# A change to a kernel

A Trainium2 kernel in raw Bass. Each change is traced through the code before it is run; then its result is given, and at the end why.

## The inputs

From the reference program:

~~~python
D_MODEL = 1024
BATCH = 1
SEQ = 256
DEPTH = 1
GRID_W = 64
N_DIFF_HEADS = 4
DIFF_HEAD_DIM = 64
DIFF_V_DIM = 2 * DIFF_HEAD_DIM
ROPE_THETA = 500000.0
ROPE_DIM = DIFF_HEAD_DIM // 4
Q_BLOCK = 128
N_NA_HEADS = 8
NA_HEAD_DIM = 64
NA_KR_MAX = 8
NA_KC = 16
A_QK_W = N_DIFF_HEADS * 2 * DIFF_HEAD_DIM
A_V_W = N_DIFF_HEADS * DIFF_V_DIM
B_W = N_NA_HEADS * NA_HEAD_DIM
IN_W = 2 * A_QK_W + A_V_W + 3 * B_W + 2 * D_MODEL
PEER_HEADS = 8
PEER_N_KEYS = 128
PEER_N_EXPERTS = PEER_N_KEYS * PEER_N_KEYS
PEER_QUERY_DIM = 256
PEER_TOPK = 16
PEER_TOKEN_BLOCK = 128
EPS = 1e-6
kernel_name = "hybrid_diffattn_natten_peer_block"
_drawn_inputs = setup_inputs
def setup_inputs(seed: int = 0) -> dict:
    key = jax.random.key(seed)
    ks = jax.random.split(key, 20)
    f32 = jnp.float32
    nrm = lambda k, shape, scale: jax.random.normal(k, shape, f32) * scale
    return {
        "x": nrm(ks[0], (BATCH, SEQ, D_MODEL), 1.0),
        "w_in": nrm(ks[1], (DEPTH, D_MODEL, IN_W), D_MODEL ** -0.5),
        "w_proj_a": nrm(ks[2], (DEPTH, A_V_W, D_MODEL), A_V_W ** -0.5),
        "w_proj_b": nrm(ks[3], (DEPTH, B_W, D_MODEL), B_W ** -0.5),
        "w_out": nrm(ks[4], (DEPTH, D_MODEL, D_MODEL), D_MODEL ** -0.5),
        "norm_mix": 1.0 + nrm(ks[5], (DEPTH, D_MODEL), 0.02),
        "norm_ffn": 1.0 + nrm(ks[6], (DEPTH, D_MODEL), 0.02),
        "norm_final": 1.0 + nrm(ks[7], (D_MODEL,), 0.02),
        "lambda_q1": nrm(ks[8], (DEPTH, DIFF_HEAD_DIM), 0.1),
        "lambda_k1": nrm(ks[9], (DEPTH, DIFF_HEAD_DIM), 0.1),
        "lambda_q2": nrm(ks[10], (DEPTH, DIFF_HEAD_DIM), 0.1),
        "lambda_k2": nrm(ks[11], (DEPTH, DIFF_HEAD_DIM), 0.1),
        "diff_subln": 1.0 + nrm(ks[12], (DEPTH, DIFF_V_DIM), 0.02),
        "na_rpb": nrm(ks[13], (DEPTH, N_NA_HEADS, 2 * NA_KR_MAX - 1, 2 * NA_KC - 1), 0.1),
        "peer_w_query": nrm(ks[14], (DEPTH, D_MODEL, PEER_HEADS * PEER_QUERY_DIM), D_MODEL ** -0.5),
        "peer_sub_keys": nrm(ks[15], (DEPTH, PEER_HEADS, 2, PEER_N_KEYS, PEER_QUERY_DIM // 2), (PEER_QUERY_DIM // 2) ** -0.5),
        "peer_u": nrm(ks[16], (DEPTH, PEER_N_EXPERTS, D_MODEL), D_MODEL ** -0.5),
        "peer_v": nrm(ks[17], (DEPTH, PEER_N_EXPERTS, D_MODEL), 0.5),
    }
def setup_inputs(seed=0):
    import zlib
    import numpy as np
    out = dict(_drawn_inputs(seed))
    spreads = {}
    factors = {'norm_final': 2.866, 'lambda_k1': 4.413, 'lambda_q2': 4.713}
    for name, (base, spread) in spreads.items():
        noise = np.random.default_rng([zlib.crc32(name.encode()), seed]).standard_normal(out[name].shape)
        drawn = base * np.exp(spread * noise) if base else spread * noise
        out[name] = __import__('jax').numpy.asarray(drawn.astype(out[name].dtype))
    for name, factor in factors.items():
        out[name] = (out[name] * factor).astype(out[name].dtype)
    return out
~~~

## The kernel

This version passes the check below. Parts that the changes do not touch are left out, as marked.

~~~python
from contextlib import ExitStack
import numpy as np
import concourse.bass as bass
from concourse import mybir
F32 = mybir.dt.float32
F32R = mybir.dt.float32r
BF16 = mybir.dt.bfloat16
U32 = mybir.dt.uint32
ALU = mybir.AluOpType
ACT = mybir.ActivationFunctionType
AX_X = mybir.AxisListType.X
P = 128
T = 256
TB = T // P
D = 1024
C = D // P
DH = 64
HA = 4
HB = 8
GRID_W, KC, KR_MAX = 64, 16, 8
ROWS = T // GRID_W
PH, NK, TOPK = 8, 128, 16
HP = PH * 2
EPS = 1e-6
LAM_INIT = 0.8 - 0.6 * float(np.exp(-0.0))
SCALE = DH ** -0.5
SINK = -3.0e38
MASKED = -1.0e30
T_QA, T_KA, T_VA = 0, HA, 2 * HA
T_QB = 3 * HA
T_KB, T_VB = T_QB + 4, T_QB + 8
T_GATE = T_QB + 12
T_PROJ = T_GATE + 16
T_OUT = T_PROJ + C
T_QUERY = T_OUT + C
T_U = T_QUERY + HP
NE_TILES = NK
T_V = T_U + NE_TILES
T_END = T_V + NE_TILES
RAW = 4
RING = 4
# ... lines 42 to 52 stand in the diff
def unit_slot(n):
# ... lines 54 to 59 stand in the diff
    return dve(t), len(same)
def build(nc, stream, vrows, const, cols, keys, bias, lamv, gfin, h1_dram, a_dram, out):
    with ExitStack() as top:
        def psum(name, shape):
            return top.enter_context(nc.psum_tensor(name, shape, F32))
        def sem(name):
            return top.enter_context(nc.semaphore(name))
# ... lines 67 to 79 stand in the diff
                vtok = sbs(mixer, "vtok", [P, TB, 8, P])
                biasm = sbs(mixer, "biasm", [P, TB, HB, T])
# ... lines 82 to 94 left out
            with ExitStack() as router:
# ... lines 96 to 109 left out
                eq = sbs(router, "eq", [P, PH * TOPK, TOPK])
# ... lines 111 to 123 stand in the diff
        with ExitStack() as uphase:
            xhi = sbs(uphase, "xhi", [P, C, T], F32R)
            xlo = sbs(uphase, "xlo", [P, C, T], F32R)
            routeT = sbs(uphase, "routeT", [P, 3, T])
# ... lines 128 to 141 stand in the diff
        pO = [psum("pO0", [P, 512]), psum("pO1", [P, 512])]
        pSS = psum("pSS", [P, 2, 512])
        pS = [pSS[:, 0, :], pSS[:, 1, :]]
        pT = [psum("pT0", [P, 512]), psum("pT1", [P, 512])]
# ... lines 146 to 152 stand in the diff
        lo_ready = sem("lo_ready")
        tile_done = sem("tile_done")
        evac_act = sem("evac_act")
        evac_dve = sem("evac_dve")
        dve_order = sem("dve_order")
        act_order = sem("act_order")
        squares = sem("squares")
        ssq_done = sem("ssq_done")
        meansq = sem("meansq")
        root = sem("root")
        normed = sem("normed")
        norm_hi = sem("norm_hi")
        norm_lo = sem("norm_lo")
# ... lines 166 to 170 left out
        bias_masked = sem("bias_masked")
# ... lines 172 to 192 left out
        h1_stored = sem("h1_stored")
        key_scores = sem("key_scores")
        sbank_taken = sem("sbank_taken")
        pick_max = sem("pick_max")
        pick_exp = sem("pick_exp")
# ... lines 198 to 200 left out
        onehot_ready = sem("onehot_ready")
        g_done = sem("g_done")
        gelu_done = sem("gelu_done")
        a_stored = [sem(f"a_stored{s}") for s in range(2)]
        a_landed = [sem(f"a_landed{s}") for s in range(4)]
        final_landed = sem("final_landed")
# ... lines 207 to 214 stand in the diff
        out_stored = sem("out_stored")
        block = top.enter_context(nc.Block())
# ... lines 217 to 239 stand in the diff
                    load(g * RAW + s, s, stream[bass.ds(g * RAW + s, 1)])
            sp.wait_ge(h1_taken, 4)
            sp.dma_start(h1_dram, h1tok[:]).then_inc(h1_stored, 16)
            with sp.Fori(T_U // RAW, T_V // RAW) as g:
                for s in range(RAW):
# ... lines 245 to 277 stand in the diff
                act.wait_ge(raw_landed[s], turn * 16)
                if isinstance(t, int) and t < RING:
# ... lines 280 to 312 stand in the diff
                    act.wait_ge(max_ready, n + 1)
# ... lines 314 to 325 left out
                if k in (T_GATE, T_GATE + 1, T_PROJ - 3, T_PROJ - 2):
                    j = {T_GATE: 0, T_GATE + 1: 1, T_PROJ - 3: 2, T_PROJ - 2: 3}[k]
                    act.wait_ge(y_full, j + 1)
                    half, b = j // 2, j % 2
                    act.activation(yhi[:, half * HA:(half + 1) * HA, b * P:(b + 1) * P], yf[:], ACT.Copy).then_inc(y_hi, 1)
            for k in range(T_PROJ, T_QUERY):
                hi_at(k + LEAD)
                if k < T_OUT:
# ... lines 334 to 349 stand in the diff
                if turns is not None:
                    act.wait_ge(a_stored[s2], turns)
                act.activation(ast[s2][:], pO[s2][:, 0:T], ACT.Gelu).then_inc(evac_act, 1)
            def store(i, s2, count):
                act.wait_ge(evac_act, count)
                act.dma_start(a_dram[bass.ds(i, 1)] if not isinstance(i, int) else a_dram[i], ast[s2][:]).then_inc(a_stored[s2], 16)
            base = evac_engine(T_U - 1)[1]
            for i in range(8):
                hi_at(T_U + i + LEAD)
                n = i
                act.wait_ge(key_scores, n + 1)
                b, q4 = n // 4, n % 4
# ... lines 362 to 391 stand in the diff
                act.activation(ghi[s % 2][:], wfull[s % 2][:], ACT.Copy).then_inc(ghi_ready, 1)
# ... lines 393 to 404 stand in the diff
            def link(ins):
                order[0] += 1
                ins.then_inc(dve_order, 1)
                dve.wait_ge(dve_order, order[0])
            def norm(k, gain0, full):
                dve.wait_ge(ssq_done, k)
# ... lines 411 to 426 stand in the diff
            dve.wait_ge(lam_exps, 1)
# ... lines 428 to 435 stand in the diff
                dve.wait_ge(probs_turned, n + 1)
# ... lines 437 to 462 left out
            for k in range(T_PROJ + 1):
# ... lines 464 to 467 left out
                    link(dve.tensor_tensor(rtmp[:, 0, :], qkT[:, k, :], K("cos"), ALU.mult))
                    dve.wait_ge(rot_done, k + 1)
                    link(dve.tensor_tensor(rtmp[:, 1, :], pM[k % 2][:, 0:T], K("sin"), ALU.mult))
# ... lines 471 to 485 left out
                for n in units_at(k, 0):
                    dve.wait_ge(scores_done, n + 1)
                    if n < UNITS_A:
                        link(dve.tensor_reduce(mx[:, n, :], pSS[:, :, 0:T], AX_X, ALU.max))
                        dve.tensor_scalar(nmx[:, n, :], mx[:, n, :], -SCALE, None, ALU.mult).then_inc(max_ready, 1)
# ... lines 491 to 497 stand in the diff
                                                 biasm[:, b, 2 * h:2 * h + 2, :], ALU.mult, ALU.add).then_inc(scores_taken, 1)
                        dve.wait_ge(scores_taken, n - UNITS_A + 1)
                        link(dve.tensor_reduce(mx[:, n, :], prob[:, n % 2, :, :], AX_X, ALU.max))
                        dve.tensor_scalar(nmx[:, n, :], mx[:, n, :], -1.0, None, ALU.mult).then_inc(max_ready, 1)
# ... lines 502 to 519 left out
            for k in range(T_PROJ, T_OUT):
# ... lines 521 to 530 left out
                dve.tensor_tensor(mlo[:, j, :], mfull[:, j % 2, :], mhi[:, j, :].bitcast(F32), ALU.subtract).then_inc(m_lo, 1)
                dve.wait_ge(m_lo, j + 1)
            for k in range(T_OUT, T_QUERY):
                j = k - T_OUT
                dve.wait_ge(tile_done, k + 1)
# ... lines 536 to 542 stand in the diff
                dve.tensor_copy(h1tok[:, b, q * 512:(q + 1) * 512], pT[j % 2][:]).then_inc(h1_taken, 1)
            def top16(vals, idx, src, work):
                link(dve.max(vals[:, 0:8], src))
                dve.max_index(idx[:, 0:8], vals[:, 0:8], src)
                link(dve.match_replace(work, vals[:, 0:8], src, SINK))
# ... lines 548 to 583 left out
            def one_hots(k, s):
                def row(a):
                    return routeT[:, a, bass.ds(k * GTOK, GTOK)].unsqueeze(2).to_broadcast([P, GTOK, P])
                io = iota[:].unsqueeze(1).to_broadcast([P, GTOK, P])
                dve.tensor_tensor(onehot[s][:, 1], row(1), io, ALU.is_equal).then_inc(dve_order, 1)
                dve.tensor_tensor(onehot[s][:, 0], row(0), io, ALU.is_equal).then_inc(dve_order, 1)
                dve.wait_ge(dve_order, k * 2 + (order[0] + 2))
# ... lines 591 to 607 stand in the diff
                dve.tensor_tensor(wfull[s % 2][:], aring[s][:], G[:, i, :] if isinstance(i, int) else G[:, bass.ds(i, 1), :], ALU.mult).then_inc(w_ready, 1)
            def low(i, s):
# ... lines 610 to 668 stand in the diff
                    pe.wait_ge(roped, k - 1)
                pe.matmul(pM[k % 2][:, 0:T], K("rot"), qkT[:, k, :], start=True, stop=True).then_inc(rot_done, 1)
# ... lines 671 to 724 left out
            def turn_y(j):
# ... lines 726 to 732 left out
                src = oA if half == 0 else oB
                last = None
# ... lines 735 to 751 stand in the diff
                    scores(n)
# ... lines 753 to 762 left out
            for k in range(T_PROJ, T_OUT):
                tile_wait(k)
                s = k % RING
                for half in range(2):
                    last = split_product(pO[k % 2][:, half * T:(half + 1) * T],
                                         [(whi[s][:, c, :], wlo[s][:, c, :], yhi[:, c, :], ylo[:, c, :]) for c in range(half * HA, (half + 1) * HA)])
                last.then_inc(tile_done, 1)
            pe.wait_ge(m_hi, C)
            pe.wait_ge(m_lo, C)
# ... lines 772 to 778 stand in the diff
                    pe.wait_ge(h1_taken, j - 1)
# ... lines 780 to 790 stand in the diff
            for i in range(8):
                b, q4 = i // 4, i % 4
                if i >= 2:
                    pe.wait_ge(sbank_taken, i - 1)
# ... lines 795 to 801 left out
            def u_tiles(start, stop, with_g):
                with pe.Fori(start // RING, stop // RING) as g:
                    for s in range(RING):
                        i = g * RING + s
                        pe.wait_ge(lo_ready, i + (T_U + 1))
# ... lines 807 to 814 stand in the diff
                            last.then_inc(g_done, 1)
            def turn_route(b):
                pe.wait_ge(routed, b + 1)
# ... lines 818 to 856 stand in the diff
    inv = (np.float32(500000.0) ** (-np.arange(0, rope, 2, dtype=np.float32) / np.float32(rope))).astype(np.float32)
    ang = (np.arange(T, dtype=np.float32)[:, None] * inv[None, :]).astype(np.float32)
    rot = np.zeros((P, P), np.float32)
    cos = np.ones((P, T), np.float32)
    sin = np.zeros((P, T), np.float32)
# ... lines 862 to 884 left out
    stream = np.concatenate([tiles(np.asarray(w_in)[0]), tiles(w_proj), tiles(np.asarray(w_out)[0]),
                             tiles(np.asarray(peer_w_query)[0]), tiles(np.asarray(peer_u)[0].T)], axis=0)
    vrows = np.asarray(peer_v)[0].reshape(NE_TILES, P, C, P)
    xT = np.asarray(x)[0].T.reshape(C, P, T).transpose(1, 0, 2)
    cols = np.concatenate([np.asarray(norm_mix)[0].reshape(C, P).T, np.asarray(norm_ffn)[0].reshape(C, P).T,
                           np.asarray(diff_subln)[0].reshape(P, 1)], axis=1)
    keys = np.asarray(peer_sub_keys)[0].reshape(HP, NK, P).transpose(2, 0, 1)
    tok = np.arange(T)
    dr = tok[None, :] // GRID_W - tok[:, None] // GRID_W + KR_MAX - 1
    dc = np.clip(tok[None, :] % GRID_W - tok[:, None] % GRID_W + KC - 1, 0, 2 * KC - 2)
    bias = np.asarray(na_rpb)[0][:, dr, dc].reshape(HB, TB, P, T).transpose(2, 1, 0, 3)
# ... lines 896 to 904 left out
    a_dram = nc.dram_tensor("a_scratch", (NE_TILES, P, T), F32).ap()
# ... lines 906 to 911 left out
~~~

## The check

Each version is built for the chip and then run in the instruction-level simulator with its race detector on. The run must end, and the outputs must be finite and agree with the reference within bounds. A version can fail by a data race, a semaphore race, a deadlock, NaN or inf, wrong values, a read of memory that it has not written, or a refusal by the build. The simulator fills memory that was never written with NaN and refuses most reads of bytes that still belong to an earlier tile. The race detector takes semaphore waits and drains, with what follows from them, as order. Queue order serves between TensorE's matmuls and transposes, except in the row-tile case below; on another engine it does not order a compute instruction's write after an earlier compute instruction's read, whatever the distance. It also counts as data races, when nothing orders them, two engines on one PSUM bank and 32-partition quadrant, reads included; two matmuls from different row tiles of one tiling mode into one bank and quadrant; and two Pool instructions in which different Q7 cores both read or both write the same 16 partitions, the cores being counted from each operand's start partition. A wait on an engine's compute instruction covers its earlier compute instructions. Most reads of SBUF or PSUM bytes last written under another tensor's name are refused, padding included.

## Change 1, to the kernel above

~~~diff
--- before.py
+++ after.py
@@ -42,11 +42,13 @@
 LEAD = 3
 UNITS_A, UNITS_B = 8, 8
 SLOT_A, SLOT_B = T_QB, T_GATE
-U_PLAIN = NE_TILES // 2
-GTOK = T // (NE_TILES - U_PLAIN)
+G_FIRST = 60
+GTOK = 4
+G_STEPS = T // GTOK
+G_END = G_FIRST + G_STEPS
 CONST = {}
 _at = 0
-for _name, _n in (("ident", P), ("iota", P), ("rot", P), ("ones", P), ("cos", T), ("sin", T), ("iota16", 16), ("mask", GRID_W)):
+for _name, _n in (("ident", P), ("iota", P), ("rot", P), ("cos", T), ("sin", T), ("iota16", 16), ("mask", GRID_W)):
     CONST[_name] = (_at, _at + _n)
     _at += _n
 N_CONST = _at
@@ -54,6 +56,12 @@
     return SLOT_A + n if n < UNITS_A else SLOT_B + n - UNITS_A
 def units_at(slot, lag):
     return [n for n in range(UNITS_A + UNITS_B) if unit_slot(n) + lag == slot]
+def token_pair(t):
+    return T_VA <= t < T_QB or T_VB <= t < T_GATE
+def bank_of(t):
+    return (t // 2) % 2 if token_pair(t) else t % 2
+def last_use(t):
+    return max((x for x in range(t) if bank_of(x) == bank_of(t)), default=None)
 def evac_engine(t):
     dve = lambda x: x < T_VA or T_PROJ <= x < T_QUERY
     same = [x for x in range(t + 1) if dve(x) == dve(t)]
@@ -67,13 +75,16 @@
         def sbs(stack, name, shape, dt=F32):
             return stack.enter_context(nc.sbuf_tensor(name, shape, dt))
         raw = [sbs(top, f"raw{s}", [P, C, P]) for s in range(RAW)]
-        whi = [sbs(top, f"whi{s}", [P, C, P], F32R) for s in range(RING)]
-        wlo = [sbs(top, f"wlo{s}", [P, C, P], F32R) for s in range(RING)]
+        whis = sbs(top, "whis", [P, RING, C, P], F32R)
+        wlos = sbs(top, "wlos", [P, RING, C, P], F32R)
+        whi = [whis[:, s] for s in range(RING)]
+        wlo = [wlos[:, s] for s in range(RING)]
         with ExitStack() as front:
             cst = sbs(front, "cst", [P, N_CONST])
             col = sbs(front, "col", [P, 2 * C + 1])
             xT = sbs(front, "xT", [P, C, T])
             rstd = sbs(front, "rstd", [P, T])
+            ones = sbs(front, "ones", [P, P])
             with ExitStack() as mixer:
                 qkT = sbs(mixer, "qkT", [P, 16, T])
                 gates = sbs(mixer, "gates", [P, 16, T])
@@ -111,13 +122,13 @@
                 route = sbs(router, "route", [P, TB, 3, PH, TOPK])
                 gsum = sbs(router, "gsum", [P, 2, PH])
                 h1tok = sbs(router, "h1tok", [P, TB, D])
-            small = sbs(front, "small", [P, 1])
         G = sbs(top, "G", [P, NK, T])
         mx = sbs(top, "mx", [P, 16, 2])
         nmx = sbs(top, "nmx", [P, 16, 2])
         zs = sbs(top, "zs", [P, 16, 2])
         rz = sbs(top, "rz", [P, 16, 2])
         lam = sbs(top, "lam", [P, 8])
+        fin = sbs(top, "fin", [P, 8])
         ssA = sbs(top, "ssA", [P, 2, TB * HA])
         ident = sbs(top, "ident", [P, P])
         iota = sbs(top, "iota", [P, P])
@@ -128,14 +139,14 @@
             onehot = [sbs(uphase, f"onehot{s}", [P, 2, GTOK, P]) for s in range(2)]
             ast = [sbs(uphase, f"ast{s}", [P, T]) for s in range(2)]
         with ExitStack() as vphase:
+            htok = sbs(vphase, "htok", [P, TB, D])
+            gf = sbs(vphase, "gf", [P, D])
+            fsq = sbs(vphase, "fsq", [P, D])
+            glo = [sbs(vphase, f"glo{s}", [P, T], F32R) for s in range(2)]
+            vpad = sbs(vphase, "vpad", [P, T])
             aring = [sbs(vphase, f"aring{s}", [P, T]) for s in range(4)]
             wfull = [sbs(vphase, f"wfull{s}", [P, T]) for s in range(2)]
             ghi = [sbs(vphase, f"ghi{s}", [P, T], F32R) for s in range(2)]
-            glo = [sbs(vphase, f"glo{s}", [P, T], F32R) for s in range(2)]
-            zero = sbs(vphase, "zero", [P, 512], BF16)
-            gf = sbs(vphase, "gf", [P, D])
-            htok = sbs(vphase, "htok", [P, TB, D])
-            fin = sbs(vphase, "fin", [P, 8])
         def K(name):
             a, b = CONST[name]
             return cst[:, a:b]
@@ -146,7 +157,11 @@
         pM = [psum("pM0", [P, 512]), psum("pM1", [P, 512])]
         acc = [[pT[0], pT[1]], [pM[0], pM[1]]]
         raw_landed = [sem(f"raw_landed{s}") for s in range(RAW)]
+        x_landed = [sem("x_landed0"), sem("x_landed1")]
+        gains_landed = sem("gains_landed")
         const_landed = sem("const_landed")
+        ones_ready = sem("ones_ready")
+        squares_dve = sem("squares_dve")
         bias_landed = sem("bias_landed")
         keys_landed = sem("keys_landed")
         hi_ready = sem("hi_ready")
@@ -207,8 +222,10 @@
         w_ready = sem("w_ready")
         ghi_ready = sem("ghi_ready")
         glo_ready = sem("glo_ready")
-        zeroed = sem("zeroed")
+        vlo_ready = sem("vlo_ready")
         acc_done = sem("acc_done")
+        h2_ready = sem("h2_ready")
+        fin_sum = sem("fin_sum")
         fin_ms = sem("fin_ms")
         fin_root = sem("fin_root")
         out_ready = sem("out_ready")
@@ -217,23 +234,28 @@
         ngroups = (T_V - RAW) // RAW
         @block.sync
         def _(sp):
-            sp.dma_start(xT[:], const["xT"]).then_inc(const_landed, 16)
+            half = C // 2
+            for q in range(2):
+                sp.dma_start(xT[:, q * half:(q + 1) * half, :], const["xT"][:, q * half:(q + 1) * half, :]).then_inc(x_landed[q], 16)
+            sp.dma_start(raw[0][:], stream[0]).then_inc(raw_landed[0], 16)
+            sp.dma_start(col[:], cols).then_inc(gains_landed, 16)
+            for t in range(1, RAW):
+                sp.dma_start(raw[t][:], stream[t]).then_inc(raw_landed[t], 16)
             sp.dma_start(cst[:], const["cst"]).then_inc(const_landed, 16)
-            sp.dma_start(ident[:], const["cst"][:, 0:P]).then_inc(const_landed, 16)
-            sp.dma_start(iota[:], const["cst"][:, P:2 * P]).then_inc(const_landed, 16)
-            sp.dma_start(col[:], cols).then_inc(const_landed, 16)
+            sp.dma_start(ident[:], const["cst"][:, CONST["ident"][0]:CONST["ident"][1]]).then_inc(const_landed, 16)
+            sp.dma_start(iota[:], const["cst"][:, CONST["iota"][0]:CONST["iota"][1]]).then_inc(const_landed, 16)
             for s in range(4):
                 sp.dma_start(rtmp[:, s // 2, (s % 2) * DH:(s % 2 + 1) * DH], lamv[s:s + 1, :].to_broadcast([P, DH])).then_inc(const_landed, 16)
-            for t in range(RAW):
-                sp.dma_start(raw[t][:], stream[t]).then_inc(raw_landed[t], 16)
-            sp.dma_start(biasm[:], bias).then_inc(bias_landed, 16)
             def load(t, s, row):
                 sp.wait_ge(lo_ready, t - RAW + 1)
                 sp.dma_start(raw[s][:], row).then_inc(raw_landed[s], 16)
-            with sp.Fori(1, T_QUERY // RAW + 1) as g:
+            for t in range(RAW, 2 * RAW):
+                load(t, t % RAW, stream[t])
+            sp.dma_start(biasm[:], bias).then_inc(bias_landed, 16)
+            with sp.Fori(2, T_QUERY // RAW + 1) as g:
                 for s in range(RAW):
                     load(g * RAW + s, s, stream[bass.ds(g * RAW + s, 1)])
-            sp.wait_ge(norm_lo, 2)
+            sp.wait_ge(norm_lo, 2 * C)
             sp.dma_start(keysT[:], keys).then_inc(keys_landed, 16)
             with sp.Fori(T_QUERY // RAW + 1, T_U // RAW) as g:
                 for s in range(RAW):
@@ -245,33 +267,54 @@
                     load(g * RAW + s, s, stream[bass.ds(g * RAW + s, 1)])
             for s in range(RAW):
                 load(T_V + s, s, vrows[s:s + 1])
-            sp.wait_ge(tile_done, T_V)
-            sp.wait_ge(g_done, NE_TILES - U_PLAIN)
-            sp.wait_ge(h1_stored, 16)
             for s in range(2):
                 sp.wait_ge(a_stored[s], 16 * (NE_TILES // 2))
-            for s in range(4):
-                sp.dma_start(aring[s][:], a_dram[s]).then_inc(a_landed[s], 16)
+            lower, upper = slice(0, C // 2), slice(C // 2, C)
+            def load_v(i, s):
+                row = vrows[i] if isinstance(i, int) else vrows[bass.ds(i, 1)].rearrange("o p c n -> (o p) c n")
+                sp.wait_ge(lo_ready, i + (T_V - RAW + 1))
+                sp.dma_start(raw[s][:, lower, :], row[:, lower, :]).then_inc(raw_landed[s], 16)
+                sp.wait_ge(vlo_ready, i - RAW + 1)
+                sp.dma_start(raw[s][:, upper, :], row[:, upper, :]).then_inc(raw_landed[s], 16)
+                sp.wait_ge(w_ready, i - 3)
+                sp.dma_start(aring[s][:], a_dram[bass.ds(i, 1)] if not isinstance(i, int) else a_dram[i]).then_inc(a_landed[s], 16)
+            for s in range(RAW):
+                load_v(RAW + s, s)
+            sp.wait_ge(tile_done, T_V)
+            sp.wait_ge(h1_stored, 16)
             sp.dma_start(gf[:], gfin.to_broadcast([P, D])).then_inc(final_landed, 16)
             sp.dma_start(htok[:], h1_dram).then_inc(final_landed, 16)
-            with sp.Fori(1, NE_TILES // RAW) as g:
+            with sp.Fori(2, NE_TILES // RAW) as g:
                 for s in range(RAW):
-                    load(g * RAW + s + T_V, s, vrows[bass.ds(g * RAW + s, 1)])
-                    sp.wait_ge(w_ready, g * RAW + s - 3)
-                    sp.dma_start(aring[s][:], a_dram[bass.ds(g * RAW + s, 1)]).then_inc(a_landed[s], 16)
-            sp.wait_ge(out_ready, TB)
-            sp.dma_start(out, htok[:]).then_inc(out_stored, 16)
-            sp.wait_ge(out_stored, 16)
+                    load_v(g * RAW + s, s)
+            for b in range(TB):
+                sp.wait_ge(out_ready, b + 1)
+                sp.dma_start(out[:, b, :], htok[:, b, :]).then_inc(out_stored, 16)
+            sp.wait_ge(out_stored, 16 * TB)
         @block.gpsimd
         def _(pool):
+            pool.memset(ones[:], 1.0).then_inc(ones_ready, 1)
+            def low(t, s):
+                pool.wait_ge(hi_ready, t + 1)
+                pool.tensor_tensor(wlo[s], raw[s][:], whi[s].bitcast(F32), ALU.subtract).then_inc(lo_ready, 1)
+            for t in range(2 * RING):
+                low(t, t % RING)
             pool.wait_ge(bias_landed, 16)
-            pool.wait_ge(const_landed, 16 * 9)
-            bview = biasm[:].rearrange("p b h (r c) -> p (b h r) c", c=GRID_W)
-            pool.tensor_tensor(bview, bview, K("mask").unsqueeze(1).to_broadcast([P, TB * HB * ROWS, GRID_W]), ALU.add).then_inc(bias_masked, 1)
-            with pool.Fori(0, T_END // RING) as g:
+            pool.wait_ge(const_landed, 16 * 7)
+            bview = biasm[:].rearrange("p b h (r c) -> p b (h r) c", c=GRID_W)
+            mask = K("mask").unsqueeze(1).to_broadcast([P, HB, GRID_W])
+            for part in range(TB * ROWS):
+                view = bview[:, part // ROWS, (part % ROWS) * HB:(part % ROWS + 1) * HB, :]
+                pool.tensor_tensor(view, view, mask, ALU.add).then_inc(bias_masked, 1)
+                low(2 * RING + part, part % RING)
+            with pool.Fori(4, T_V // RING) as g:
+                for s in range(RING):
+                    low(g * RING + s, s)
+            with pool.Fori(T_V // RING, T_END // RING) as g:
                 for s in range(RING):
                     pool.wait_ge(hi_ready, g * RING + s + 1)
-                    pool.tensor_tensor(wlo[s][:], raw[s][:], whi[s][:].bitcast(F32), ALU.subtract).then_inc(lo_ready, 1)
+                    pool.tensor_tensor(wlo[s][:, 0:C // 2, :], raw[s][:, 0:C // 2, :], whi[s][:, 0:C // 2, :].bitcast(F32),
+                                       ALU.subtract).then_inc(lo_ready, 1)
         @block.scalar
         def _(act):
             def hi(t, s, turn):
@@ -280,33 +323,40 @@
                     pass
                 else:
                     act.wait_ge(tile_done, t - RING + 1)
-                act.activation(whi[s][:], raw[s][:], ACT.Copy).then_inc(hi_ready, 1)
+                act.activation(whi[s], raw[s][:], ACT.Copy).then_inc(hi_ready, 1)
+            def landings(t):
+                return t // RAW + 1 + max(0, t // RAW - T_V // RAW)
             def hi_at(t):
                 if t < T_END:
-                    hi(t, t % RING, t // RAW + 1)
+                    hi(t, t % RING, landings(t))
             def norm(k, full, sq):
                 act.wait_ge(meansq, k)
                 act.activation(rstd[:], rstd[:], ACT.Sqrt).then_inc(root, 1)
                 for c in range(C):
                     act.wait_ge(normed, C * (k - 1) + c + 1)
                     act.activation(xhi[:, c, :], full[:, c, :], ACT.Copy).then_inc(norm_hi, 1)
-            act.wait_ge(const_landed, 16 * 9)
-            act.activation(gates[:, 0:C, :], xT[:], ACT.Square).then_inc(squares, 1)
-            for t in range(LEAD):
-                hi_at(t)
+            act.preload_act_table(ACT.Sqrt)
+            act.wait_ge(x_landed[0], 16)
+            act.activation(gates[:, 0:C // 2, :], xT[:, 0:C // 2, :], ACT.Square).then_inc(squares, 1)
+            hi_at(0)
+            hi_at(1)
+            norm(1, qkT, gates)
+            hi_at(2)
             act.wait_ge(lam_sums, 1)
             act.activation(lam[:, 2:4], lam[:, 0:2], ACT.Exp).then_inc(lam_exps, 1)
-            norm(1, qkT, gates)
             for k in range(T_PROJ):
                 hi_at(k + LEAD)
-                if k >= T_VA:
+                if token_pair(k):
+                    if k % 2:
+                        act.wait_ge(tile_done, k + 1)
+                        v = k - 1 - T_VA if k < T_QB else k - 1 - T_VB + HA
+                        act.activation(vtok[:, :, v:v + 2, :], pO[bank_of(k)][:].rearrange("p (b v n) -> p b v n", b=TB, v=2),
+                                       ACT.Copy).then_inc(evac_act, 2)
+                elif k >= T_VA:
                     act.wait_ge(tile_done, k + 1)
-                    src = pO[k % 2][:, 0:T]
+                    src = pO[bank_of(k)][:, 0:T]
                     if k >= T_GATE:
                         act.activation(gates[:, k - T_GATE, :], src, ACT.Tanh, scale=0.5).then_inc(evac_act, 1)
-                    elif T_VA <= k < T_QB or T_VB <= k:
-                        v = k - T_VA if k < T_QB else k - T_VB + HA
-                        act.activation(vtok[:, :, v, :], src.rearrange("p (b n) -> p b n", b=TB), ACT.Copy).then_inc(evac_act, 1)
                     else:
                         act.activation(qkT[:, k - T_QB + 8, :], src, ACT.Copy).then_inc(evac_act, 1)
                 for n in units_at(k, 0):
@@ -334,16 +384,18 @@
                     j = k - T_PROJ
                     act.wait_ge(m_full, j + 1)
                     act.activation(mhi[:, j, :], mfull[:, j % 2, :], ACT.Copy).then_inc(m_hi, 1)
-            for c in range(C):
-                act.wait_ge(evac_dve, evac_engine(T_OUT + c)[1])
-                act.activation(gates[:, c, :], xT[:, c, :], ACT.Square).then_inc(squares, 1)
+                elif k == T_OUT:
+                    act.preload_act_table(ACT.Sqrt)
+                if k > T_OUT:
+                    act.wait_ge(evac_dve, evac_engine(k - 1)[1])
+                    act.activation(gates[:, k - 1 - T_OUT, :], xT[:, k - 1 - T_OUT, :], ACT.Square).then_inc(squares, 1)
+            act.wait_ge(evac_dve, evac_engine(T_QUERY - 1)[1])
+            act.activation(gates[:, C - 1, :], xT[:, C - 1, :], ACT.Square).then_inc(squares, 1)
             norm(2, qkT, gates)
             for k in range(T_QUERY, T_U):
                 hi_at(k + LEAD)
                 act.wait_ge(tile_done, k + 1)
                 act.activation(qp[:, k - T_QUERY, :], pO[k % 2][:, 0:T], ACT.Copy).then_inc(evac_act, 1)
-                if k >= T_QUERY + 4 and (k - T_QUERY) % 2 == 1:
-                    pass
             act.preload_act_table(ACT.Gelu)
             def gelu(t, i, s2, turns):
                 act.wait_ge(tile_done, t + 1)
@@ -362,30 +414,35 @@
                 act.activation(sc[:, b, q4 * 4:(q4 + 1) * 4, :], pS[n % 2].rearrange("p (h k) -> p h k", h=4), ACT.Copy).then_inc(sbank_taken, 1)
                 gelu(T_U + i, i, i % 2, None if i < 2 else 16 * (i // 2))
                 store(i, i % 2, base + i + 1)
-            place_exp = {20: 0, 40: 1}
-            i0 = 8
-            for stop in (20, 40, U_PLAIN):
+            def u_step(g, s):
+                i = g * 4 + s
+                hi(i + (T_U + LEAD), (s + LEAD) % RING, g + (T_U // RAW + (s + LEAD) // RAW + 1))
+                gelu(i + T_U, i, s % 2, (g * 2 + s // 2) * 16)
+                store(i, s % 2, i + (base + 1))
+                return i
+            for b, (i0, stop) in enumerate(((8, 20), (20, 40))):
                 with act.Fori(i0 // 4, stop // 4) as g:
                     for s in range(4):
-                        i = g * 4 + s
-                        hi(i + (T_U + LEAD), (s + LEAD) % RING, g + (T_U // RAW + (s + LEAD) // RAW + 1))
-                        gelu(i + T_U, i, s % 2, (g * 2 + s // 2) * 16)
-                        store(i, s % 2, i + (base + 1))
-                if stop in place_exp:
-                    b = place_exp[stop]
-                    act.wait_ge(pick_max, b + 1)
-                    act.activation(route[:, b, 2, :, :], route[:, b, 2, :, :], ACT.Exp).then_inc(pick_exp, 1)
-                    act.preload_act_table(ACT.Gelu)
-                i0 = stop
-            with act.Fori(U_PLAIN // 4, NE_TILES // 4) as g:
+                        u_step(g, s)
+                act.wait_ge(pick_max, b + 1)
+                act.activation(route[:, b, 2, :, :], route[:, b, 2, :, :], ACT.Exp).then_inc(pick_exp, 1)
+                act.preload_act_table(ACT.Gelu)
+            with act.Fori(40 // 4, G_FIRST // 4) as g:
                 for s in range(4):
-                    i = g * 4 + s
-                    hi(i + (T_U + LEAD), (s + LEAD) % RING, g + (T_U // RAW + (s + LEAD) // RAW + 1))
-                    gelu(i + T_U, i, s % 2, (g * 2 + s // 2) * 16)
-                    store(i, s % 2, i + (base + 1))
-                    act.wait_ge(g_done, i - U_PLAIN + 1)
-                    act.activation(G[:, :, bass.ds((i - U_PLAIN) * GTOK, GTOK)].rearrange("p i t -> p t i"),
+                    u_step(g, s)
+            with act.Fori(G_FIRST // 4, G_END // 4) as g:
+                for s in range(4):
+                    i = u_step(g, s)
+                    act.wait_ge(g_done, i - G_FIRST + 1)
+                    act.activation(G[:, :, bass.ds((i - G_FIRST) * GTOK, GTOK)].rearrange("p i t -> p t i"),
                                    pS[s % 2].rearrange("p (t i) -> p t i", t=GTOK), ACT.Copy).then_inc(sbank_taken, 1)
+            for s in range(4):
+                act.wait_ge(a_stored[s % 2], 16 * (s // 2 + 1))
+                act.dma_start(aring[s][:], a_dram[s]).then_inc(a_landed[s], 16)
+            with act.Fori(G_END // 4, NE_TILES // 4) as g:
+                for s in range(4):
+                    u_step(g, s)
+            act.preload_act_table(ACT.Sqrt)
             def w_hi(i, s):
                 act.wait_ge(w_ready, i + 1)
                 act.wait_ge(tile_done, i + (T_V - 1))
@@ -393,12 +450,18 @@
             with act.Fori(0, NE_TILES // 4 - 1) as g:
                 for s in range(4):
                     w_hi(g * 4 + s, s)
-                    hi(g * 4 + (s + T_V + LEAD), (s + LEAD) % RING, g + (T_V // RAW + (s + LEAD) // RAW + 1))
+                    hi(g * 4 + (s + T_V + LEAD), (s + LEAD) % RING, g * 2 + landings(T_V + s + LEAD))
             for i in range(NE_TILES - 4, NE_TILES):
                 w_hi(i, i)
                 hi_at(T_V + i + LEAD)
-            act.wait_ge(fin_ms, 1)
-            act.activation(fin[:, 2:4], fin[:, 0:2], ACT.Sqrt).then_inc(fin_root, 1)
+            for b in range(TB):
+                act.wait_ge(h2_ready, 2 * (b + 1))
+                if b:
+                    act.wait_ge(fin_sum, b)
+                act.activation(fsq[:], htok[:, b, :], ACT.Square, accum_out=fin[:, b:b + 1]).then_inc(fin_sum, 1)
+            for b in range(TB):
+                act.wait_ge(fin_ms, b + 1)
+                act.activation(fin[:, 4 + b:5 + b], fin[:, 2 + b:3 + b], ACT.Sqrt).then_inc(fin_root, 1)
         @block.vector
         def _(dve):
             order = [0]
@@ -411,16 +474,21 @@
                 dve.tensor_scalar(rstd[:], pM[0][:, 0:T], 1.0 / D, EPS, ALU.mult, ALU.add).then_inc(meansq, 1)
                 dve.wait_ge(root, k)
                 link(dve.reciprocal(rstd[:], rstd[:]))
-                for c in range(C):
-                    dve.scalar_tensor_tensor(full[:, c, :], xT[:, c, :], col[:, gain0 + c:gain0 + c + 1], rstd[:],
-                                             ALU.mult, ALU.mult).then_inc(normed, 1)
-                dve.wait_ge(normed, C * k)
-                for c in range(C):
-                    dve.wait_ge(norm_hi, C * (k - 1) + c + 1)
-                    ins = dve.tensor_tensor(xlo[:, c, :], full[:, c, :], xhi[:, c, :].bitcast(F32), ALU.subtract)
-                    if c == C - 1:
-                        ins.then_inc(norm_lo, 1)
-            dve.wait_ge(const_landed, 16 * 9)
+                for c in range(C + 1):
+                    if c < C:
+                        dve.scalar_tensor_tensor(full[:, c, :], xT[:, c, :], col[:, gain0 + c:gain0 + c + 1], rstd[:],
+                                                 ALU.mult, ALU.mult).then_inc(normed, 1)
+                    if c >= 1:
+                        done = C * (k - 1) + c
+                        dve.wait_ge(normed, done)
+                        dve.wait_ge(norm_hi, done)
+                        dve.tensor_tensor(xlo[:, c - 1, :], full[:, c - 1, :], xhi[:, c - 1, :].bitcast(F32), ALU.subtract).then_inc(norm_lo, 1)
+            dve.wait_ge(x_landed[1], 16)
+            dve.tensor_tensor(gates[:, C // 2:C, :], xT[:, C // 2:C, :], xT[:, C // 2:C, :], ALU.mult).then_inc(squares_dve, 1)
+            dve.wait_ge(x_landed[0], 16)
+            dve.wait_ge(gains_landed, 16)
+            norm(1, 0, qkT)
+            dve.wait_ge(const_landed, 16 * 7)
             for m in range(2):
                 link(dve.tensor_tensor(mtmp[:, m, 0:DH], rtmp[:, m, 0:DH], rtmp[:, m, DH:2 * DH], ALU.mult))
             dve.tensor_reduce(lam[:, 0:2], mtmp[:, :, 0:DH], AX_X, ALU.add).then_inc(lam_sums, 1)
@@ -428,8 +496,7 @@
             link(dve.tensor_tensor(lam[:, 4:5], lam[:, 3:4], lam[:, 2:3], ALU.subtract))
             link(dve.tensor_scalar(lam[:, 5:6], lam[:, 4:5], -LAM_INIT, None, ALU.add))
             link(dve.tensor_scalar(lam[:, 6:7], col[:, 2 * C:2 * C + 1], 1.0 - LAM_INIT, None, ALU.mult))
-            norm(1, 0, qkT)
-            dve.wait_ge(norm_lo, 1)
+            dve.wait_ge(norm_lo, C)
             def take_turned(n):
                 if n >= 2:
                     dve.wait_ge(pv_done, n - 1)
@@ -491,7 +558,7 @@
                     else:
                         h, b = (n - UNITS_A) % HA, (n - UNITS_A) // HA
                         if n == UNITS_A:
-                            dve.wait_ge(bias_masked, 1)
+                            dve.wait_ge(bias_masked, TB * ROWS)
                         if n - 2 >= UNITS_A:
                             dve.wait_ge(probs_turned, n - 1)
                         dve.scalar_tensor_tensor(prob[:, n % 2, :, :], pSS[:, :, 0:T], SCALE,
@@ -536,7 +603,7 @@
                 dve.scalar_tensor_tensor(xT[:, j, :], pO[k % 2][:, 0:T], 0.5, xT[:, j, :], ALU.mult, ALU.add).then_inc(evac_dve, 1)
             dve.wait_ge(evac_dve, evac_engine(T_QUERY - 1)[1])
             norm(2, C, qkT)
-            dve.wait_ge(norm_lo, 2)
+            dve.wait_ge(norm_lo, 2 * C)
             for j in range(4):
                 dve.wait_ge(h1_turned, j + 1)
                 b, q = j // 2, j % 2
@@ -591,17 +658,13 @@
                 dve.tensor_tensor(onehot[s][:, 1], onehot[s][:, 1], row(2), ALU.mult).then_inc(onehot_ready, 1)
             one_hots(0, 0)
             one_hots(1, 1)
-            n_steps = NE_TILES - U_PLAIN
+            n_steps = G_STEPS
             with dve.Fori(1, n_steps // 2) as g:
                 for s in range(2):
                     dve.wait_ge(g_done, g * 2 + s - 1)
                     one_hots(g * 2 + s, s)
             order[0] += 2 * n_steps
             dve.wait_ge(g_done, n_steps)
-            dve.wait_ge(tile_done, T_V)
-            for s in range(2):
-                dve.wait_ge(a_stored[s], 16 * (NE_TILES // 2))
-            dve.memset(zero[:], 0.0).then_inc(zeroed, 1)
             dve.wait_ge(sbank_taken, 8 + n_steps)
             def weights(i, s, turn):
                 dve.wait_ge(a_landed[s], turn * 16)
@@ -610,59 +673,70 @@
                 dve.wait_ge(w_ready, i + 1)
                 dve.wait_ge(ghi_ready, i + 1)
                 dve.tensor_tensor(glo[s % 2][:], wfull[s % 2][:], ghi[s % 2][:].bitcast(F32), ALU.subtract).then_inc(glo_ready, 1)
+            def v_low(i, s):
+                dve.wait_ge(hi_ready, i + (T_V + 1))
+                dve.tensor_tensor(wlo[s][:, C // 2:C, :], raw[s][:, C // 2:C, :], whi[s][:, C // 2:C, :].bitcast(F32),
+                                  ALU.subtract).then_inc(vlo_ready, 1)
             weights(0, 0, 1)
             weights(1, 1, 1)
+            for i in range(LEAD):
+                v_low(i, i)
             with dve.Fori(0, NE_TILES // 4 - 1) as g:
                 for s in range(4):
                     low(g * 4 + s, s)
                     dve.wait_ge(glo_ready, g * 4 + s + 1)
                     weights(g * 4 + s + 2, (s + 2) % 4, g + ((s + 2) // 4 + 1))
+                    v_low(g * 4 + s + LEAD, (s + LEAD) % RING)
             for i in range(NE_TILES - 4, NE_TILES):
                 low(i, i)
                 dve.wait_ge(glo_ready, i + 1)
                 if i + 2 < NE_TILES:
                     weights(i + 2, (i + 2) % 4, (i + 2) // 4 + 1)
+                if i + LEAD < NE_TILES:
+                    v_low(i + LEAD, (i + LEAD) % RING)
             dve.wait_ge(final_landed, 32)
-            dve.wait_ge(acc_done, 1)
             for b in range(TB):
+                dve.wait_ge(acc_done, b + 1)
                 for q in range(2):
-                    link(dve.tensor_tensor(htok[:, b, q * 512:(q + 1) * 512], acc[b][q][:], htok[:, b, q * 512:(q + 1) * 512], ALU.add))
+                    part = htok[:, b, q * 512:(q + 1) * 512]
+                    dve.tensor_tensor(part, acc[b][q][:], part, ALU.add).then_inc(h2_ready, 1)
             for b in range(TB):
-                sq = G[:, 0:4, :].rearrange("p a b -> p (a b)")
-                link(dve.tensor_tensor(sq, htok[:, b], htok[:, b], ALU.mult))
-                link(dve.tensor_reduce(fin[:, 4 + b:5 + b], sq, AX_X, ALU.add))
-            dve.tensor_scalar(fin[:, 0:2], fin[:, 4:6], 1.0 / D, EPS, ALU.mult, ALU.add).then_inc(fin_ms, 1)
-            dve.wait_ge(fin_root, 1)
-            link(dve.reciprocal(fin[:, 6:8], fin[:, 2:4]))
+                dve.wait_ge(fin_sum, b + 1)
+                dve.tensor_scalar(fin[:, 2 + b:3 + b], fin[:, b:b + 1], 1.0 / D, EPS, ALU.mult, ALU.add).then_inc(fin_ms, 1)
+            dve.wait_ge(h2_ready, 2 * TB)
             for b in range(TB):
+                dve.wait_ge(fin_root, b + 1)
+                link(dve.reciprocal(fin[:, 6 + b:7 + b], fin[:, 4 + b:5 + b]))
                 dve.scalar_tensor_tensor(htok[:, b], htok[:, b], fin[:, 6 + b:7 + b], gf[:], ALU.mult, ALU.mult).then_inc(out_ready, 1)
         @block.tensor
         def _(pe):
-            def split_product(dst, terms):
+            def split_product(dst, terms, norm_base=None):
                 last = None
                 for c, (sh, sl, mh, ml) in enumerate(terms):
+                    if norm_base is not None:
+                        pe.wait_ge(norm_lo, norm_base + c + 1)
                     for q, (st, mv) in enumerate(((sh, mh), (sh, ml), (sl, mh))):
                         last = pe.matmul(dst, st, mv, start=(c == 0 and q == 0), stop=(c == len(terms) - 1 and q == 2))
                 return last
             def tile_wait(t):
                 pe.wait_ge(lo_ready, t + 1)
-                if t >= 2:
-                    by_dve, count = evac_engine(t - 2)
+                if last_use(t) is not None:
+                    by_dve, count = evac_engine(last_use(t))
                     pe.wait_ge(evac_dve if by_dve else evac_act, count)
-            def tile(s, bank, mh, ml):
-                return split_product(pO[bank][:, 0:T], [(whi[s][:, c, :], wlo[s][:, c, :], mh[:, c, :], ml[:, c, :]) for c in range(C)])
-            def token_tile(s, bank):
+            def tile(s, bank, mh, ml, norm_base=None):
+                return split_product(pO[bank][:, 0:T], [(whi[s][:, c, :], wlo[s][:, c, :], mh[:, c, :], ml[:, c, :]) for c in range(C)], norm_base)
+            def token_tiles(s, bank):
                 last = None
                 for b in range(TB):
                     tok = slice(b * P, (b + 1) * P)
-                    last = split_product(pO[bank][:, tok], [(xhi[:, c, tok], xlo[:, c, tok], whi[s][:, c, :], wlo[s][:, c, :]) for c in range(C)])
+                    last = split_product(pO[bank][:, b * 2 * P:(b + 1) * 2 * P],
+                                         [(xhi[:, c, tok], xlo[:, c, tok], whis[:, s:s + 2, c, :], wlos[:, s:s + 2, c, :]) for c in range(C)])
                 return last
-            def sum_of_squares(k):
-                last = None
-                for c in range(C):
-                    pe.wait_ge(squares, 1 if k == 1 else 1 + c + 1)
-                    last = pe.matmul(pM[0][:, 0:T], K("ones"), gates[:, c, :], start=c == 0, stop=c == C - 1)
-                last.then_inc(ssq_done, 1)
+            def square_sum(c, sem, count):
+                pe.wait_ge(sem, count)
+                ins = pe.matmul(pM[0][:, 0:T], ones[:], gates[:, c, :], start=c == 0, stop=c == C - 1)
+                if c == C - 1:
+                    ins.then_inc(ssq_done, 1)
             def rotate(k):
                 pe.wait_ge(evac_dve, k + 1)
                 if k >= 2:
@@ -735,17 +809,21 @@
                 for h in range(HA):
                     last = pe.transpose(pT[j % 2][:, h * P:(h + 1) * P], src[:, b, h, :], ident[:])
                 last.then_inc(y_turned, 1)
-            pe.wait_ge(const_landed, 16 * 9)
-            sum_of_squares(1)
-            pe.wait_ge(norm_lo, 1)
-            pe.wait_ge(norm_hi, C)
+            pe.wait_ge(ones_ready, 1)
+            for c in range(C):
+                square_sum(c, squares if c < C // 2 else squares_dve, 1)
             for k in range(T_PROJ):
-                tile_wait(k)
-                if T_VA <= k < T_QB or T_VB <= k < T_GATE:
-                    last = token_tile(k % RING, k % 2)
+                if token_pair(k):
+                    if k % 2 == 0:
+                        tile_wait(k)
+                    else:
+                        pe.wait_ge(lo_ready, k + 1)
+                        token_tiles(k % RING - 1, bank_of(k)).then_inc(tile_done, 2)
                 else:
-                    last = tile(k % RING, k % 2, xhi, xlo)
-                last.then_inc(tile_done, 1)
+                    tile_wait(k)
+                    tile(k % RING, bank_of(k), xhi, xlo, 0 if k == 0 else None).then_inc(tile_done, 1)
+                if k == 0:
+                    pe.wait_ge(const_landed, 16 * 7)
                 if 1 <= k <= T_VA:
                     rotate(k - 1)
                 for n in units_at(k, 0):
@@ -772,7 +850,10 @@
             for k in range(T_OUT, T_QUERY):
                 tile_wait(k)
                 tile(k % RING, k % 2, mhi, mlo).then_inc(tile_done, 1)
-            sum_of_squares(2)
+                if k >= T_OUT + 2:
+                    square_sum(k - T_OUT - 2, squares, 1 + k - T_OUT - 1)
+            for c in (C - 2, C - 1):
+                square_sum(c, squares, 1 + c + 1)
             for j in range(4):
                 b, q = j // 2, j % 2
                 if j >= 2:
@@ -780,11 +861,9 @@
                 for c in range(4):
                     last = pe.transpose(pT[j % 2][:, c * P:(c + 1) * P], xT[:, q * 4 + c, b * P:(b + 1) * P], ident[:])
                 last.then_inc(h1_turned, 1)
-            pe.wait_ge(norm_hi, 2 * C)
-            pe.wait_ge(norm_lo, 2)
             for k in range(T_QUERY, T_U):
                 tile_wait(k)
-                tile(k % RING, k % 2, xhi, xlo).then_inc(tile_done, 1)
+                tile(k % RING, k % 2, xhi, xlo, C if k == T_QUERY else None).then_inc(tile_done, 1)
             pe.wait_ge(keys_landed, 16)
             pe.wait_ge(evac_act, evac_engine(T_U - 1)[1])
             n = 0
@@ -807,8 +886,8 @@
                         pe.wait_ge(evac_act, i + (base - 1))
                         tile(s, s % 2, xhi, xlo).then_inc(tile_done, 1)
                         if with_g:
-                            pe.wait_ge(onehot_ready, i - U_PLAIN + 1)
-                            pe.wait_ge(sbank_taken, i - U_PLAIN + 7)
+                            pe.wait_ge(onehot_ready, i - G_FIRST + 1)
+                            pe.wait_ge(sbank_taken, i - G_FIRST + 7)
                             for tok in range(GTOK):
                                 last = pe.matmul(pS[s % 2][:, tok * P:(tok + 1) * P], onehot[s % 2][:, 1, tok, :], onehot[s % 2][:, 0, tok, :],
                                                  start=True, stop=True)
@@ -818,39 +897,42 @@
                 for a in range(3):
                     last = pe.transpose(pM[b][:, a * P:(a + 1) * P], route[:, b, a].rearrange("p h k -> p (h k)"), ident[:])
                 last.then_inc(route_turned, 1)
-            u_tiles(8, U_PLAIN, False)
+            u_tiles(8, G_FIRST, False)
             turn_route(0)
             turn_route(1)
-            u_tiles(U_PLAIN, NE_TILES, True)
-            pe.wait_ge(zeroed, 1)
+            u_tiles(G_FIRST, G_END, True)
+            u_tiles(G_END, NE_TILES, False)
             pe.wait_ge(route_taken, 2)
             pe.wait_ge(h1_taken, 4)
-            for b in range(TB):
-                for q in range(2):
-                    pe.matmul(acc[b][q][:], zero[:, 0:P], zero[:], start=True, stop=False)
-            with pe.Fori(0, NE_TILES // RING) as g:
+            def v_tile(i, s, first=False, final=False):
+                pe.wait_ge(lo_ready, i + (T_V + 1))
+                pe.wait_ge(vlo_ready, i + 1)
+                pe.wait_ge(glo_ready, i + 1)
+                vh = whi[s].rearrange("p c n -> p (c n)")
+                vl = wlo[s].rearrange("p c n -> p (c n)")
+                last = None
+                for b in range(TB):
+                    wh, wl = ghi[s % 2][:, b * P:(b + 1) * P], glo[s % 2][:, b * P:(b + 1) * P]
+                    for n, (st, mv) in enumerate(((wh, vh), (wh, vl), (wl, vh))):
+                        for q in range(2):
+                            last = pe.matmul(acc[b][q][:], st, mv[:, q * 512:(q + 1) * 512], start=first and n == 0, stop=final and n == 2)
+                    if final:
+                        last.then_inc(acc_done, 1)
+                if not final:
+                    last.then_inc(tile_done, 1)
+            for s in range(RING):
+                v_tile(s, s, first=s == 0)
+            with pe.Fori(1, NE_TILES // RING - 1) as g:
                 for s in range(RING):
-                    pe.wait_ge(lo_ready, g * RING + (s + T_V + 1))
-                    pe.wait_ge(glo_ready, g * RING + s + 1)
-                    vh = whi[s][:].rearrange("p c n -> p (c n)")
-                    vl = wlo[s][:].rearrange("p c n -> p (c n)")
-                    for b in range(TB):
-                        wh, wl = ghi[s % 2][:, b * P:(b + 1) * P], glo[s % 2][:, b * P:(b + 1) * P]
-                        for st, mv in ((wh, vh), (wh, vl), (wl, vh)):
-                            for q in range(2):
-                                last = pe.matmul(acc[b][q][:], st, mv[:, q * 512:(q + 1) * 512], start=False, stop=False)
-                    last.then_inc(tile_done, 1)
-            for b in range(TB):
-                for q in range(2):
-                    last = pe.matmul(acc[b][q][:], zero[:, 0:P], zero[:], start=False, stop=True)
-            last.then_inc(acc_done, 1)
+                    v_tile(g * RING + s, s)
+            for s in range(RING):
+                v_tile(NE_TILES - RING + s, s, final=s == RING - 1)
 def constants():
     c = np.zeros((P, N_CONST), np.float32)
     def put(name, a):
         c[:, CONST[name][0]:CONST[name][1]] = a
     put("ident", np.eye(P, dtype=np.float32))
     put("iota", np.arange(P, dtype=np.float32)[None, :])
-    put("ones", 1.0)
     put("iota16", np.arange(16, dtype=np.float32)[None, :])
     rope = DH // 4
     half = rope // 2
~~~

### Trace

1. The diff, in order.
- Constants: `G_FIRST`=60, `GTOK`=4, `G_STEPS`=64, `G_END`=124; "ones" leaves `CONST`.
- Helpers: `token_pair`, `bank_of`, `last_use`.
- SBUF: `whis`/`wlos` merged, `ones` in front, `small` gone, `fin` to top, vphase reordered with `fsq` and `vpad`; new semaphores.
- SP: split `xT` load, `gains_landed`, `const_landed` at 7, `load_v` in halves, output per block.
- Pool: `memset` of `ones`, mask in 8 parts, lower half of `wlo` in the V phase.
- Act: norm before the lambda exps, paired V evacuation, squares inside the T_OUT loop, G window 60..123, `aring` DMAs, final squares.
- DVE: half of the squares, interleaved norm, `v_low`, new tail.
- PE: waits per chunk, `token_tiles`, `square_sum`, `v_tile` without the zero matmuls.

2. Indices: T_QB=12, T_GATE=24, T_PROJ=40, T_OUT=48, T_QUERY=56, T_U=72, T_V=200, T_END=328.

3. Space. `cst` loses 512 B and `ones` adds 512 B, so the mixer and router offsets hold. Top: raw, whis and wlos 49152; G 131072; four stat tensors 512; lam 32; fin 32; ssA 64; ident and iota 1024; uphase 16384+3072+8192+2048=29696. The sum is 211584, below about 208 KiB. It fits.

4. Does a vphase tensor land on live uphase bytes? `htok`+`gf`+`fsq` = 16 KiB lie on xhi/xlo; `glo`+`vpad` = 3 KiB on `routeT`; `aring` on onehot0; `wfull` and `ghi` on onehot1; `ast` at 27 KiB is untouched. The `aring` DMAs follow the act loop whose last trip waits `g_done` 123-60+1=64, so every onehot read is over. DVE waits `g_done` 64 before `wfull` and `glo`. SP waits `tile_done` T_V before `htok` and `gf`. Act writes `fsq` after all U tiles. All closed.

5. Start. Act squares chunks 0..3 after `x_landed[0]`, DVE chunks 4..7 after `x_landed[1]`; PE waits `squares` 1 or `squares_dve` 1, and `ones_ready`. `col` is covered by `gains_landed`. `const_landed` receives cst, ident, iota and four lambda rows: 7. PE waits for it after tile 0, before `rot` and `ident` are used. Could act's norm before the lambda exps block? DVE also runs `norm(1)` first and needs `root` and `norm_hi` from that same act code. No cycle.

6. Interleaved norm. At c=1 DVE waits `normed` 1 and `norm_hi` 1, then writes `xlo[0]` and raises `norm_lo`; the last is 8. PE's tile 0 waits c+1 per chunk; `norm_lo` follows `norm_hi`, so xhi is covered too. DVE waits `norm_lo` C before evacuating onto qkT. The second norm uses base 8 and ends at 16, matching SP's `2 * C`.

7. Pool and loads. Pool does tiles 0..7, then waits for the bias, which SP issues after loads 4..7 (these need `lo_ready` 1..4). hi(7) needs `tile_done` 4, which tiles 0..3 give. Eight mask parts each cover [P, 8, 64]: `part // 4` picks b and `(part % 4) * 8` the rows, 32 rows per b. lows 8..15 follow and the Fori starts at 16. DVE waits `bias_masked` 8 at slot 24. Closed.

8. Token pairs are 8/9 and 20/21 (bank 0), 10/11 and 22/23 (bank 1). `last_use(8)`=6, `last_use(10)`=7, `last_use(12)`=9 with evac_act count 2, `last_use(13)`=11 with count 4. The pair's slots are 0,1 for k=9 and 2,3 for k=11. PE writes 256 columns per b, and the evacuation reads "p (b v n)", the same layout. The second group's start clears the bank's bits but not the data, by the Trainium skill's PSUM page, and the first group is complete. hi(12) needs `tile_done` 9, given by the pair 8/9, which needs lo_ready 10, and hi(9) came at act's k=6. The pair 10/11 needs hi(11), issued at act's k=8 with `tile_done` 8. No cycle.

9. Is an increment of 2 legal, and a [P,2,128] moving operand against a [P,256] destination? The skill's overview gives compute semaphores an increment of 1, while a DMA's larger increments are described as added up. Element counts agree (256) and the later dims are steps within a partition. A builder refusal cannot be excluded from the printed lines; this stays as residual risk.

10. Second squares. Act at k=49 squares chunk 0 after tile 48 is evacuated; PE at k=50 waits `squares` 2, and c=1 waits 3. The last two wait 8 and 9, and the total is 1+8=9. DVE's earlier pM[0] reads precede evac of tile 48, hence `squares` 2. `gates` reads in the T_PROJ loop precede it too. PE needs hi(50), given at act's k=47. Closed.

11. G window. Step 0 is i=60, s=0, onehot 0, bank pS[0], `sbank_taken` 7 (key group 6 used bank 0). The middle step i=92 waits `onehot_ready` 33 and `sbank_taken` 39. The last is i=123: `onehot_ready` 64, `sbank_taken` 70. DVE then waits 72. G covers dead front memory; `h1tok`'s read by SP may lie under G, and neither the offsets nor the chain into the onehots are altered. That is not judged.

12. V raw landings. Tiles 200..203 wait 51. Tile 204 waits 53, two DMAs. Loop: g=1,s=0 is t=207 with 2+51=53. Last t=327: 82+31=113, and slot 3 gets 51+2*31=113. The next lower half of a slot waits `lo_ready` of that tile, hence after act's landing wait, so no later increment can fill it. Lower bytes are freed by Pool's `lo_ready`, upper by `vlo_ready`, and act's read precedes both.

13. V deadlock test. SP's load_v(4) needs lo_ready 201, vlo_ready 1, w_ready 1. DVE's v_low(0) needs hi_ready 201 from act's u_step 125. load_v(7) needs v_low(3), which needs hi(203) after w_hi(0) and `tile_done` 200, and w_ready 4, which needs ghi_ready 2 and again `tile_done` 200. None needs `htok`. At trip i, v_low(i+3) needs hi(T_V+i+3), hence V tiles 0..i-1; those need glo and vlo already issued. The tail ends at v_low(127). No cycle.

14. wlo's upper half: v_low waits `hi_ready`, and that hi waited `tile_done` of the slot's previous tile. Pool's half has the same chain. PE waits both `lo_ready` and `vlo_ready`. glo: low(2) waits ghi_ready 3, which follows `tile_done` T_V+1, so tile 0's reads are over.

15. Are the accumulators reset without the zero matmuls? The four acc banks are separate; tile 0 uses start for n==0 once per bank, and everything after adds. `route_taken` 2 and `h1_taken` 4 free pM and pT. `acc_done` reaches 2, one per b, and DVE reads pT while PE writes pM.

16. `aring`: act's DMA of rows 0..3 waits `a_stored` 16 or 32; row 3 is the second store of slot 1. SP waits 16*64 in both before row 4, and w_ready i-3 before reusing the slot.

17. Tail. h2_ready 2 then 4; fsq's rewrite waits fin_sum 1. fin columns: sums 0,1, means 2,3, roots 4,5, reciprocals 6,7. DVE overwrites htok[0] after fin_root 1, which act issues behind both squares. The output waits out_ready b+1 and ends at 32.

18. Weighing. No race, cycle or unwritten read appears. The riskiest new access is DVE's write of the upper `wlo` half beside PE and Pool, closed by `dve.wait_ge(hi_ready, i + (T_V + 1))`; next is the raw refill in halves, closed by `sp.wait_ge(vlo_ready, i - RAW + 1)`. What remains is a possible build refusal from step 9. The forecast is a pass.

Verdict before the run: it passes the check (chance of passing: 84 in 100).

### Result

The version passed the check.

## Why change 1 passed

A near version read memory that it had not written, or went out of bounds:

~~~text
RuntimeError: Attempt to read data for sbuf tensor ones (id: 51) accessed memory that's potentially conflicting with
  - qkT (line 76, 
~~~

From that version to this one:

~~~diff
--- before.py
+++ after.py
@@ -49,5 +49,5 @@
 CONST = {}
 _at = 0
-for _name, _n in (("ident", P), ("iota", P), ("rot", P), ("ones", P), ("cos", T), ("sin", T), ("iota16", 16), ("mask", GRID_W)):
+for _name, _n in (("ident", P), ("iota", P), ("rot", P), ("cos", T), ("sin", T), ("iota16", 16), ("mask", GRID_W)):
     CONST[_name] = (_at, _at + _n)
     _at += _n
@@ -85,4 +85,5 @@
             xT = sbs(front, "xT", [P, C, T])
             rstd = sbs(front, "rstd", [P, T])
+            ones = sbs(front, "ones", [P, P])
             with ExitStack() as mixer:
                 qkT = sbs(mixer, "qkT", [P, 16, T])
@@ -122,5 +123,4 @@
                 gsum = sbs(router, "gsum", [P, 2, PH])
                 h1tok = sbs(router, "h1tok", [P, TB, D])
-            ones = sbs(front, "ones", [P, P])
         G = sbs(top, "G", [P, NK, T])
         mx = sbs(top, "mx", [P, 16, 2])
@@ -934,5 +934,4 @@
     put("ident", np.eye(P, dtype=np.float32))
     put("iota", np.arange(P, dtype=np.float32)[None, :])
-    put("ones", 1.0)
     put("iota16", np.arange(16, dtype=np.float32)[None, :])
     rope = DH // 4
~~~

The new `ones` matrix is the delicate spot. Pool writes it once, `pool.memset(ones[:], 1.0)`, but PE reads it in both sums of squares. Between them `norm(1, 0, qkT)` and the projections fill `qkT`. `ones = sbs(front, "ones", [P, P])` now stands after `rstd` and before `with ExitStack() as mixer:`, so it holds 512 bytes of its own while mixer and router tensors live. `cst` lost the same 512 bytes, so `col`, `xT` and `rstd` move down by 512 bytes and the offsets from the mixer on are unchanged. `G` may take the bytes later: the last read, `square_sum` for chunk C - 1, comes before the second norm.

In the near version the same allocation stood after the router stack had closed. Its bytes were then those freed by the mixer, beginning where `qkT` begins. Its message names a read of `ones` that conflicts with `qkT`. It gives no instruction; likely it is the second sum's matmul, since `qkT` has been written by then and `ones` is never set again. The deciding rule, that most reads of bytes last written under another tensor's name are refused, comes from the check and the message; that a closed stack's space is reused comes from the code's allocation pattern and that message.

On a chip. No chip run of this version is shown, and a pass in the simulator leaves that open.

The trace in hindsight. The forecast was right. Step 3 comes closest to the decisive place: it counts `ones` at 512 B against the loss in `cst` and says the offsets hold, but it never asks which tensors share those bytes between the two sums. Step 5 checks only `ones_ready`, the first read; step 10 checks the second sum's counts, not its stationary operand. Step 18 ranks the upper `wlo` half and the raw refill highest, and the near version broke elsewhere. The recount agrees: 211584 bytes, landings 53 and 113, `sbank_taken` 70 and 72. Step 10 on the `gates` reads and step 11 on `h1tok`'s offset rest on left-out lines. The pass settles step 9's doubt for the build and simulator: the increment of 2 and the two-tile moving operand were accepted.

To carry over. When a constant becomes its own tensor written once, list every read up to the last, and check that it shares no bytes with tensors that are written between those reads.
